# A change to a kernel

A Trainium2 kernel in raw Bass. Each change is traced through the code before it is run; then its result is given, and at the end why.

## The inputs

From the reference program:

~~~python
D_MODEL = 1024
BATCH = 1
SEQ = 1024
DEPTH = 2
DEC_BATCH = 8
DEC_SEQ = 4
PAST_LEN = 4096
PAGE_SIZE = 128
D_HEAD = 64
H_SB = 8
H_DSA = 8
KV_DSA = 2
H_IDX = 8
D_IDX = 64
DSA_TOPK = 256
Q_BLOCK = 128
ROPE_THETA = 10000.0
RK_N = 64
RK_H = D_MODEL // RK_N
RK_DECAY_LORA = 64
RK_AAA_LORA = 64
RK_GATE_LORA = 160
RK_GN_EPS = 64e-5
D_FF = 2816
CONV_W = 3
NORM_EPS = 1e-6
N_ATT_LAYERS = (DEPTH + 1) // 2
N_RWKV_LAYERS = DEPTH // 2
ATT_WIDTH = (H_SB + H_DSA) * D_HEAD
SPLIT_SIZES = (H_SB * D_HEAD, H_SB * D_HEAD, H_SB * D_HEAD,
               H_DSA * D_HEAD, KV_DSA * D_HEAD, KV_DSA * D_HEAD,
               H_IDX * D_IDX, D_IDX, H_IDX)
SPLIT_POINTS = [int(s) for s in np.cumsum(SPLIT_SIZES)[:-1]]
ATT_IN = int(sum(SPLIT_SIZES))
kernel_name = 'sb_dsa_rwkv7_convffn_step'
~~~

The reference program's inputs, by name, type and shape:

~~~text
x_prompt: float32 [1, 1024, 1024]
x_sample: float32 [8, 4, 1024]
cache_sb_k: float32 [1, 320, 128, 8, 64]
cache_sb_v: float32 [1, 320, 128, 8, 64]
cache_dsa_k: float32 [1, 320, 128, 2, 64]
cache_dsa_v: float32 [1, 320, 128, 2, 64]
cache_idx_k: float32 [1, 320, 128, 64]
page_table: int32 [8, 32]
state_wkv: float32 [1, 8, 16, 64, 64]
state_shift: float32 [1, 8, 1024]
state_ffn_conv: float32 [2, 8, 2, 5632]
norm_mix_pre: float32 [2, 1024]
norm_mix_post: float32 [2, 1024]
norm_ffn_pre: float32 [2, 1024]
norm_ffn_post: float32 [2, 1024]
att_w_in: float32 [1, 1024, 2888]
att_w_out: float32 [1, 1024, 1024]
rk_mix: float32 [1, 6, 1024]
rk_w_r: float32 [1, 1024, 1024]
rk_w_k: float32 [1, 1024, 1024]
rk_w_v: float32 [1, 1024, 1024]
rk_w_o: float32 [1, 1024, 1024]
rk_w0: float32 [1, 1024]
rk_w1: float32 [1, 1024, 64]
rk_w2: float32 [1, 64, 1024]
rk_a0: float32 [1, 1024]
rk_a1: float32 [1, 1024, 64]
rk_a2: float32 [1, 64, 1024]
rk_g1: float32 [1, 1024, 160]
rk_g2: float32 [1, 160, 1024]
rk_k_k: float32 [1, 1024]
rk_k_a: float32 [1, 1024]
rk_r_k: float32 [1, 16, 64]
rk_ln_w: float32 [1, 1024]
rk_ln_b: float32 [1, 1024]
ffn_w_up: float32 [2, 1024, 5632]
ffn_conv_w: float32 [2, 3, 5632]
ffn_conv_b: float32 [2, 5632]
ffn_w_down: float32 [2, 2816, 1024]
~~~

## The kernel

This version passes the check below. Parts that the changes do not touch are left out, as marked.

~~~python
from contextlib import ExitStack
import concourse.bass as bass
from concourse import mybir
F32 = mybir.dt.float32
BF16 = mybir.dt.bfloat16
I32 = mybir.dt.int32
ACT = mybir.ActivationFunctionType
ALU = mybir.AluOpType
AX = mybir.AxisListType
P = 128
D = 1024
KD = D // P
SEQ = 1024
NT = SEQ // P
NB, NQ = 8, 4
NS = NB * NQ
T = SEQ + NS
NCH = 3
CW = T // NCH
PAST = 4096
PAGE = 128
NPG = PAST // PAGE
DH = 64
HP = 4
# ... lines 25 to 28 left out
TOPK = 256
LOW = -3e38
OFF_KA, OFF_VA, OFF_QB, OFF_KB, OFF_VB, OFF_QI, OFF_KI, OFF_WI = 512, 1024, 1536, 2048, 2176, 2304, 2816, 2880
class Link:
    def __init__(self, eng, sem):
        self.eng, self.sem, self.base, self.n, self.start = eng, sem, 0, 0, 0
    def __call__(self, ins):
        ins.then_inc(self.sem, 1)
        self.n += 1
        self.eng.wait_ge(self.sem, self.base + self.n)
    def enter(self, i, per):
        self.start = self.base + self.n
        self.base, self.n = i * per + self.start, 0
    def leave(self, times, per):
        assert self.n == per, (self.n, per)
        self.base, self.n = self.start + times * per, 0
class Stage:
# ... lines 46 to 50 left out
    def sb(self, name, shape, dt=F32):
        return self.ctx.enter_context(self.nc.sbuf_tensor(f"{self.name}_{name}", shape, dt))
    def ps(self, name, shape, dt=F32):
        return self.ctx.enter_context(self.nc.psum_tensor(f"{self.name}_{name}", shape, dt))
    def sem(self, name):
        s = self.nc.alloc_semaphore(f"{self.name}_{name}")
        self.sems.append(s)
        return s
    def block(self):
        return self.ctx.enter_context(self.nc.Block())
# ... lines 61 to 72 left out
        made = s.sem("made")
        block = s.block()
# ... lines 75 to 100 left out
        tp = [s.ps(f"tp{i}", [P, KD, P]) for i in range(2)]
        loaded, turned, copied, saved = s.sem("loaded"), s.sem("turned"), s.sem("copied"), s.sem("saved")
        block = s.block()
# ... lines 104 to 126 left out
def stage_norm(nc, K, name, src, gain, dst, residual=None, square=None):
# ... lines 128 to 133 left out
        loaded, squared_a, squared_v, summed, rooted, inverted, scaled, added = (s.sem(x) for x in (
            "loaded", "squared_a", "squared_v", "summed", "rooted", "inverted", "scaled", "added"))
        block = s.block()
# ... lines 137 to 185 left out
        cos, sin, half = (free[:, i, :] for i in range(3))
        acc = [s.ps(f"acc{u}", [P, NCH, 512]) for u in range(2)]
        w_loaded = [s.sem(f"w_loaded{u}") for u in range(2)]
        tables, product, taken, steps = s.sem("tables"), s.sem("product"), s.sem("taken"), s.sem("steps")
        block = s.block()
# ... lines 191 to 282 left out
        row = [s.sb(f"row{i}", [P, 3, 512]) for i in range(2)]
        tp = [s.ps(f"tp{i}", [P, 3, 512]) for i in range(2)]
        turned, taken, stored, stepped = s.sem("turned"), s.sem("taken"), [s.sem(f"stored{i}") for i in range(2)], s.sem("stepped")
        block = s.block()
# ... lines 287 to 334 left out
CHOOSING = [qt for qt in range(NT) if (qt + 1) * P > TOPK]
CHOSEN_EARLY = CHOOSING
def index_scores(A, qt):
    at = sum((t + 1) * P for t in CHOOSING if t < qt)
# ... lines 339 to 345 left out
        block = s.block()
# ... lines 347 to 382 left out
def stage_stick_prompt(nc, K, A, oT):
    steps = [(qc, lt, par) for qc in range(2) for lt in range(qc * 4 + 3, -1, -1) for par in range(2)]
# ... lines 385 to 388 left out
        qc, lt, _ = steps[j]
        return max(lt - qc * 4, 0) * P
    B = 4
    with Stage(nc, "stick") as s:
        kst, qst = s.sb("kst", [P, SEQ]), s.sb("qst", [P, SEQ])
        capped, expd, sp_, wgt = (s.sb(x, [P, B, 512]) for x in ("capped", "expd", "softplus", "weight"))
        later = s.sb("later", [P, 2, B, 512])
        o_sb = s.sb("o_sb", [P, 512])
        best, passed = s.sb("best", [P, 8]), s.sem("passed")
# ... lines 398 to 404 left out
        block = s.block()
# ... lines 406 to 417 left out
                def scores(j):
                    qc, lt, par = steps[j]
                    c = col0(j)
                    pe.wait_ge(w_ready, n * i + j + 1)
                    h = slice(par * DH, par * DH + DH)
                    pe.matmul(z[j % B][:, c:512], kst[h, lt * P:(lt + 1) * P], qst[h, qc * 512 + c:qc * 512 + 512],
                              start=True, stop=False, skip_group_check=True).then_inc(z_ready, 1)
# ... lines 425 to 434 left out
                def output(j):
                    qc, lt, par = steps[j]
                    if j == first[qc]:
                        pe.wait_ge(o_copied, 2 * i + qc + 1)
                        pe.matmul(o[qc][:, :], K.zeros16[:, 0:P], K.zeros16[:, :], start=True, stop=False,
                                  skip_group_check=True)
                    if j in diag:
                        pe.wait_ge(w_masked, len(diag) * i + diag.index(j) + 1)
                    else:
                        pe.wait_ge(w_ready, n * i + j + 1 + B)
                    for q in range(col0(j) // P, 4):
                        last = pe.matmul(o[qc][:, q * P + par * DH:q * P + par * DH + DH], wgt[:, j % B, q * P:(q + 1) * P],
                                         A.vtok[:, lt, bass.ds(i * P + par * DH, DH)], start=False, stop=False,
                                         skip_group_check=True)
                    last.then_inc(w_used, 1)
# ... lines 450 to 490 left out
        def _(dve):
            dve.sem_inc(o_copied, 2)
            link = Link(dve, chain)
            sums = [j for j in range(n) if steps[j][1] > 0]
            rounds = [qt for _ in range(TOPK // 8 // HP) for qt in CHOSEN_EARLY]
            per = len(diag) + 2 * len(rounds)
            with dve.Fori(0, HP) as i:
                link.enter(i, per)
                for m in range(n + 3):
                    for qt in rounds[len(rounds) * m // (n + 3):len(rounds) * (m + 1) // (n + 3)]:
                        score = index_scores(A, qt)
# ... lines 502 to 523 left out
                    qc, lt, par = steps[j]
                    c = col0(j)
                    dve.wait_ge(ln_r, n * i + j + 1)
                    soft = sp_[:, j % B, c:512]
# ... lines 528 to 532 left out
                    if j in sums:
                        k = j // 2
                        new = later[:, par, (k + 1) % B, :]
# ... lines 536 to 544 left out
def stage_sparse_prompt(nc, K, A, oT):
    units = [(qt, h) for qt in range(NT) for h in range(8)]
    H = len(units)
    with Stage(nc, "sparse") as s:
        bias = s.sb("bias", [P, SEQ])
        best = s.sb("best", [P, 8])
        masked, prob, probT = ([s.sb(f"{x}{i}", [P, SEQ]) for i in range(2)] for x in ("masked", "prob", "probT"))
# ... lines 552 to 555 left out
        turned_ps = s.ps("turned", [P, 1024])
# ... lines 557 to 561 left out
        block = s.block()
# ... lines 563 to 567 left out
        def _(pe):
# ... lines 569 to 585 left out
            def output(j):
                qt, h = units[j]
                pe.wait_ge(p_taken, j + 1)
                if h == 0 and qt > 0:
                    pe.wait_ge(scaled, qt)
                for l in range(qt + 1):
                    last = pe.matmul(o[:, h * DH:(h + 1) * DH], probT[j % 2][:, l * P:(l + 1) * P],
                                     A.vtok[:, l, 512 + (h % 2) * DH:512 + (h % 2) * DH + DH], start=(l == 0), stop=(l == qt))
                last.then_inc(o_ready, 1)
                if h == 7:
                    pe.wait_ge(scaled, qt + 1)
                    if qt > 0:
                        pe.wait_ge(o_taken, qt)
                    for r in range(HP):
                        last = pe.transpose(oTp[:, r * P:(r + 1) * P], o_sb[:, r * P:(r + 1) * P], K.ident[:, :])
                    last.then_inc(o_turned, 1)
            for j in range(H):
# ... lines 603 to 605 left out
                if j >= 2:
                    output(j - 2)
            turn(H - 1)
            output(H - 2)
            output(H - 1)
        @block.scalar
        def _(act):
            act.preload_act_table_set("natural_log_exp_and_others")
            def take(j):
# ... lines 615 to 617 left out
                if j >= 2:
                    act.wait_ge(o_ready, j - 1)
                act.activation(probT[j % 2][:, 0:w], turned_ps[:, 0:w], ACT.Copy).then_inc(p_taken, 1)
            def finish(qt):
                act.wait_ge(o_turned, qt + 1)
                act.activation(oT[:, HP:2 * HP, qt * P:(qt + 1) * P], oTp[:, :].rearrange("p (r q) -> p r q", r=HP),
                               ACT.Copy).then_inc(o_taken, 1)
            for j, (qt, h) in enumerate(units):
# ... lines 626 to 629 left out
                act.activation(prob[j % 2][:, 0:w], masked[j % 2][:, 0:w], ACT.Exp, bias=negtop[j % 4][:, 0:1],
                               scale=DH ** -0.5, accum_out=total[qt % 2][:, h:h + 1]).then_inc(expd, 1)
# ... lines 632 to 638 left out
        def _(dve):
            link = Link(dve, chain)
            def normalise(qt):
                dve.wait_ge(expd, 8 * qt + 8)
                link(dve.reciprocal(inv[qt % 2][:, :], total[qt % 2][:, :]))
                dve.wait_ge(o_ready, 8 * qt + 8)
                if qt > 0:
                    dve.wait_ge(o_turned, qt)
                dve.tensor_tensor(o_sb[:, :].rearrange("p (h d) -> p h d", h=8), o[:, :].rearrange("p (h d) -> p h d", h=8),
                                  inv[qt % 2][:, :].unsqueeze(2).to_broadcast([P, 8, DH]), ALU.mult).then_inc(scaled, 1)
            for j, (qt, h) in enumerate(units):
                w = width(qt)
                if h == 0 and qt in CHOOSING:
                    score = index_scores(A, qt)
                    for _ in range(0 if qt in CHOSEN_EARLY else TOPK // 8):
                        link(dve.max(best[:, :], score))
                        link(dve.match_replace(score, best[:, :], score, LOW))
                    link(dve.tensor_scalar(bias[:, 0:w], score, LOW / 2, FILL, ALU.is_gt, ALU.mult))
                    link(dve.tensor_tensor(bias[:, w - P:w], bias[:, w - P:w], K.causal[:, :], ALU.add))
                if h == 0 and width(qt) <= TOPK:
                    link(dve.memset(bias[:, 0:w], 0.0))
                    link(dve.tensor_tensor(bias[:, w - P:w], bias[:, w - P:w], K.causal[:, :], ALU.add))
                dve.wait_ge(product, j + 1)
                if j >= 2:
                    dve.wait_ge(expd, j - 1)
                dve.tensor_tensor_reduce(masked[j % 2][:, 0:w], prod[j % 2][:, 0:w], bias[:, 0:w], 1.0, FILL, ALU.add, ALU.max,
                                         top[j % 4][:, :]).then_inc(masked_r, 1)
                dve.wait_ge(masked_r, j + 1)
                dve.tensor_scalar(negtop[j % 4][:, :], top[j % 4][:, :], -(DH ** -0.5), None, ALU.mult).then_inc(negated, 1)
                if h == 1 and qt > 0:
                    normalise(qt - 1)
            normalise(NT - 1)
def page_numbers(nc, eng, pages, at, n, n_pool):
    _, values = nc.values_load_multi_w_load_instructions(
        pages[0:1, bass.ds(at, n)], engines=[eng.engine], min_val=0, max_val=n_pool - 1,
# ... lines 674 to 901 stand in the diff
    NC = NPG // G
    CH = G * PAGE
    ic = I.cache_idx_k[0]
    n_pool = ic.shape[0]
    NR = 3
    order = [(c, b) for c in range(NC) for b in range(NB)]
    with Stage(nc, "sindex") as s:
        pages = s.sb("pages", [1, NB * NPG], I32)
        score = A.score
        ring = s.sb("ring", [P, NR, G, DH])
        kT = s.sb("kT", [P, 2, CH])
        relu = s.sb("relu", [P, 2, CH])
        qi = s.sb("qi", [DH, NB, 8, NQ])
        wi8, pick8, pick4 = s.sb("wi8", [8, NS]), s.sb("pick8", [8, 8, NQ]), s.sb("pick4", [NQ, 8, NQ])
        wall, same = s.sb("wall", [NS, NS]), A.same
        wsel = s.sb("wsel", [P, 2, NS])
        tp = [s.ps(f"tp{i}", [P, 512]) for i in range(2)]
        prod = [s.ps(f"prod{i}", [P, 512]) for i in range(2)]
        acc = [s.ps(f"acc{i}", [P, 512]) for i in range(2)]
        misc = s.ps("misc", [P, 512])
        (table, built, laid, small, small_taken, steps, turned, copied, product, relued, chunk_done, chunk_taken) = (
            s.sem(x) for x in ("table", "built", "laid", "small", "small_taken", "steps", "turned", "copied", "product",
                               "relued", "chunk_done", "chunk_taken"))
        arrived = [s.sem(f"arrived{i}") for i in range(NR)]
        block = s.block()
        N = len(order)
        @block.sync
        def _(sp):
            sp.dma_start(pages[:, :], I.page_table.rearrange("(o b) n -> o (b n)", o=1)).then_inc(table, 16)
            sp.wait_ge(table, 16)
            def load(n, b, c, cache, width, free):
                if free is not None:
                    sp.wait_ge(*free)
                numbers = page_numbers(nc, sp, pages, b * NPG + c * G, G, n_pool)
                for u in range(G):
                    sp.dma_start(ring[:, n % NR, u, 0:width], cache[bass.ds(numbers[u], 1)].rearrange("o p n -> p (o n)"))\
                      .then_inc(arrived[n % NR], 16)
            for n, (c, b) in enumerate(order):
                load(n, b, c, ic, DH, (turned, n - NR + 1) if n >= NR else None)
        @block.gpsimd
        def _(pool):
            for t in (pick8, pick4):
                pool.memset(t[:], 1.0).then_inc(built, 1)
            pool.memset(wsel[:], 0.0).then_inc(built, 1)
            pool.wait_ge(built, 3)
            for t, pattern, mul in ((pick8, [[-1, 8], [0, NQ]], 1), (pick4, [[0, 8], [-1, NQ]], 1)):
                pool.affine_select(out=t[:], in_=t[:], compare_op=ALU.is_equal, fill=0.0, base=0, pattern=pattern,
                                   channel_multiplier=mul).then_inc(built, 1)
        @block.tensor
        def _(pe):
            pe.wait_ge(built, 5)
            pe.transpose(misc[0:8, 0:NS], A.wtok[0:NS, NT, :], K.ident[0:NS, 0:NS]).then_inc(small, 1)
# ... lines 954 to 960 left out
            pe.wait_ge(laid, 1)
            def turn(n, width):
                pe.wait_ge(arrived[n % NR], 16 * G * (n // NR + 1))
                if n >= 2:
                    pe.wait_ge(copied, n - 1)
                for u in range(G):
                    last = pe.transpose(tp[n % 2][0:width, u * P:(u + 1) * P], ring[:, n % NR, u, 0:width], K.ident[:, :])
                last.then_inc(turned, 1)
            def index_product(n, b, keys, cols):
                if n >= 8 and n % 4 == 0:
                    pe.wait_ge(relued, n // 4 - 1)
                rows = slice(n % 4 * NS, (n % 4 + 1) * NS)
                pe.matmul(prod[n // 4 % 2][rows, 0:cols], qi[:, b, :, :].rearrange("p h q -> p (h q)"), keys,
                          start=True, stop=True).then_inc(product, 1)
            def index_sum(r, cols):
                c, half = r // 2, r % 2
# ... lines 977 to 1041 left out
def stage_sparse_sample(nc, K, A, I, O, oT):
    L = PAST + NQ
    G = 4
    NC = NPG // G
    CH = G * PAGE
    kc = I.cache_dsa_k[0].rearrange("n p g d -> n p (g d)")
    vc = I.cache_dsa_v[0].rearrange("n p g d -> n p (g d)")
    n_pool = kc.shape[0]
    NR = 3
    order = [(c, b) for c in range(NC) for b in range(NB)]
    with Stage(nc, "ssparse") as s:
        pages = s.sb("pages", [1, NB * NPG], I32)
# ... lines 1054 to 1056 left out
        ring = spare[:, 0:NR * G * P].rearrange("p (r u n) -> p r u n", r=NR, u=G)
        kT = s.sb("kT", [P, 2, CH])
        biasc = s.sb("biasc", [NS, 2, CH])
        qd = s.sb("qd", [P, NB, 2, HP, NQ])
        rep = s.sb("rep", [NS, NB, 8, NQ])
        vnew = spare[0:NQ, NR * G * P:(NR * G + NB) * P].rearrange("p (b n) -> p b n", b=NB)
        top, negtop, total, inv = (s.sb(x, [P, 2]) for x in ("top", "negtop", "total", "inv"))
        o_sb = s.sb("o_sb", [P, P])
        tp = [s.ps(f"tp{i}", [P, 512]) for i in range(2)]
# ... lines 1066 to 1072 left out
        arrived = [s.sem(f"arrived{i}") for i in range(NR)]
        block = s.block()
        N = len(order)
        @block.sync
        def _(sp):
# ... lines 1078 to 1080 left out
            def load(n, b, c, cache, width, free):
                if free is not None:
                    sp.wait_ge(*free)
                numbers = page_numbers(nc, sp, pages, b * NPG + c * G, G, n_pool)
                for u in range(G):
                    sp.dma_start(ring[:, n % NR, u, 0:width], cache[bass.ds(numbers[u], 1)].rearrange("o p n -> p (o n)"))\
                      .then_inc(arrived[n % NR], 16)
            for n, (c, b) in enumerate(order):
                load(n, b, c, kc, P, (turned, n - NR + 1) if n >= NR else None)
            for m in range(N):
                hb, c, b4 = m // (NC * 4), m % (NC * 4) // 4, m % 4
# ... lines 1092 to 1094 left out
        def _(pool):
# ... lines 1096 to 1098 left out
            pool.affine_select(out=rep[:], in_=rep[:], compare_op=ALU.is_equal, fill=0.0, base=0,
                               pattern=[[-NQ, NB], [0, 8], [-1, NQ]], channel_multiplier=1).then_inc(built, 1)
# ... lines 1101 to 1275 left out
def stage_linear(nc, K, name, src, kt, loads, n, dst, lead=None):
# ... lines 1277 to 1285 left out
        block = s.block()
# ... lines 1287 to 1326 left out
def attention_out_loads(w):
    W = w[0:HP * P].rearrange("(k p) n -> p k n", p=P)
    S = w[HP * P:].rearrange("(g r d) n -> g d r n", g=2, r=HP)
# ... lines 1330 to 1335 left out
        rows = s.sb("rows", [M, 4, P])
        tp = s.ps("tp", [P, 4, M])
        tq = s.ps("tq", [P, 2, 512])
        loaded, turned, taken = s.sem("loaded"), s.sem("turned"), s.sem("taken")
        block = s.block()
# ... lines 1341 to 1370 left out
        product, evacuated, conved, gelued, steps, zeroed = (s.sem(x) for x in (
            "product", "evacuated", "conved", "gelued", "steps", "zeroed"))
        block = s.block()
# ... lines 1374 to 1438 left out
        tp = [s.ps(f"tp{i}", [18, 4, P]) for i in range(2)]
        turned, taken, stored = s.sem("turned"), s.sem("taken"), s.sem("stored")
        block = s.block()
# ... lines 1442 to 1478 left out
        block = s.block()
# ... lines 1480 to 1485 left out
        rows = s.sb("rows", [P, 2, D])
        tp = [s.ps(f"tp{i}", [P, KD, P]) for i in range(2)]
        turned, taken = s.sem("turned"), s.sem("taken")
        stored = [s.sem(f"stored{i}") for i in range(2)]
        block = s.block()
# ... lines 1491 to 1517 left out
VECTORS = ("mix0", "mix1", "mix2", "mix3", "mix4", "mix5", "w0", "a0", "k_k", "k_a", "r_k", "ln_w", "ln_b")
CHUNK = 64
# ... lines 1520 to 1529 left out
        rows = s.sb("rows", [n_vec * KD, P])
# ... lines 1531 to 1533 left out
        tp = s.ps("tp", [P, n_vec * KD])
        tq = s.ps("tq", [P, KD, NB])
        tr = s.ps("tr", [1 + NB, KD, P])
        loaded, turned, taken, picked, stored = (s.sem(x) for x in ("loaded", "turned", "taken", "picked", "stored"))
        block = s.block()
        src = [I.rk_mix[0][j] for j in range(6)] + [x[0] for x in (I.rk_w0, I.rk_a0, I.rk_k_k, I.rk_k_a)]
# ... lines 1540 to 1572 left out
        block = s.block()
# ... lines 1574 to 1591 left out
        block = s.block()
# ... lines 1593 to 1639 left out
        rows = s.sb("rows", [NS, D])
        tp = s.ps("tp", [NS, KD, P])
        turned, taken, stored = s.sem("turned"), s.sem("taken"), s.sem("stored")
        block = s.block()
# ... lines 1644 to 1664 left out
        squared, summed, rooted, steps, filled = (s.sem(x) for x in ("squared", "summed", "rooted", "steps", "filled"))
        block = s.block()
# ... lines 1667 to 1704 left out
def stage_recurrence(nc, K, S, O, y):
    H = 16
    HG = 4
    with Stage(nc, "scan") as s:
        r, rate, kk, bb, kf, v = (s.sb(x, [P, KD, P]) for x in ("r", "rate", "kk", "bb", "kf", "v"))
        L, before, after, minus = (s.sb(x, [P, KD, P]) for x in ("L", "exp_before", "exp_after", "exp_minus"))
        AR = s.sb("AR", [P, KD, 2, P])
        BF = s.sb("BF", [P, 2, KD, P])
# ... lines 1713 to 1730 left out
        block = s.block()
# ... lines 1732 to 1975 left out
        st = s.sb("state", [P, DH, DH])
# ... lines 1977 to 1983 left out
        loaded, exped, steps, stored, vk_made, out_made = (s.sem(x) for x in (
            "loaded", "exped", "steps", "stored", "vk_made", "out_made"))
        block = s.block()
# ... lines 1987 to 2042 left out
        rows = s.sb("rows", [NS, D])
        tp = s.ps("tp", [P, KD, NS])
        loaded, turned, taken = s.sem("loaded"), s.sem("turned"), s.sem("taken")
        block = s.block()
# ... lines 2047 to 2060 left out
    VR, VW, VB = (VECTORS.index(x) for x in ("r_k", "ln_w", "ln_b"))
# ... lines 2062 to 2067 left out
        steps, product, rooted, filled, used = s.sem("steps"), s.sem("product"), s.sem("rooted"), s.sem("filled"), s.sem("used")
        loaded = [s.sem(f"loaded{i}") for i in range(2)]
        asked = s.sem("asked")
        block = s.block()
# ... lines 2072 to 2127 left out
    S.new = {n: nc.dram_tensor(f"s_{n}_new", (NS, D), F32).ap() for n in ("r", "rate", "kk", "bb", "kf", "v")}
# ... lines 2129 to 2164 left out
    def sb(c, name, shape, dt=F32):
        return c.enter_context(nc.sbuf_tensor(name, shape, dt))
    with ctx:
        K.ones, K.ident = sb(ctx, "ones", [P, P]), sb(ctx, "ident", [P, P])
        K.eps = sb(ctx, "eps", [P, 1])
        K.x_save = nc.dram_tensor("x_save", (P, KD, T), F32).ap()
        oT = sb(ctx, "oT", [P, KD, T])
        with ExitStack() as att:
            K.negones, K.tri, K.before, K.bound, K.causal = (
                sb(att, n, [P, P]) for n in ("negones", "tri", "before", "bound", "causal"))
            K.one = sb(att, "one", [P, 1])
            K.zeros16 = sb(att, "zeros16", [P, 512], BF16)
# ... lines 2177 to 2179 left out
            A.qa, A.ka, A.qb, A.qi = (sb(att, n, [P, HP, T]) for n in ("qa", "ka", "qb", "qi"))
# ... lines 2181 to 2183 left out
            A.vtok = sb(att, "vtok", [P, NT, 640])
# ... lines 2185 to 2191 left out
            with nc.sbuf_tensor("scores", [P, sum((qt + 1) * P for qt in CHOOSING)], F32) as A.scores:
# ... lines 2193 to 2243 left out
    I, O, K = Names(), Names(), Names()
# ... lines 2245 to 2248 left out
     I.rk_r_k, I.rk_ln_w, I.rk_ln_b, I.ffn_w_up, I.ffn_conv_w, I.ffn_conv_b, I.ffn_w_down) = (aps[n] for n in NAMES)
# ... lines 2250 to 2255 left out
~~~

## The check

Each version is built for the chip and then run in the instruction-level simulator with its race detector on. The run must end, and the outputs must be finite and agree with the reference within bounds. A version can fail by a data race, a semaphore race, a deadlock, NaN or inf, wrong values, a read of memory that it has not written, or a refusal by the build. The simulator fills memory that was never written with NaN and refuses most reads of bytes that still belong to an earlier tile.

## Change 1, to the kernel above

~~~diff
--- before.py
+++ after.py
@@ -674,228 +674,284 @@
         skip_runtime_bounds_check_because="the load that the page number addresses has its own check against the cache's end")
     return values
 def stage_stick_sample(nc, K, A, I, O, oT):
-    NP1 = NPG + 1
-    G = 8
-    NG = NPG // G
-    C = 32
+    CP = 2
+    CK = CP * PAGE
+    NC = NPG // CP
+    PP = 4 * CP
+    KR, VR = 12, 8
+    ROWS = 32
     kc = I.cache_sb_k[0].rearrange("n p h d -> n p (h d)")
     vc = I.cache_sb_v[0].rearrange("n p h d -> n p (h d)")
     n_pool = kc.shape[0]
+    steps = []
+    for half in range(2):
+        steps.append((half, None, None))
+        steps += [(half, c, half * NC + NC - 1 - c) for c in range(NC - 1, -1, -1)]
+    paged = [j for j, st in enumerate(steps) if st[1] is not None]
+    n_pages = NB * NPG
     with Stage(nc, "sstick") as s:
-        pages = s.sb("pages", [1, NB * NPG], I32)
-        kring, vring = s.sb("kring", [P, G, 512]), s.sb("vring", [P, G, 512])
-        kT = s.sb("kT", [P, 2, 512])
-        knew, vnew = s.sb("knew", [P, HP, P]), s.sb("vnew", [P, 512])
-        q, qnow = s.sb("q", [P, HP, NB, 8]), s.sb("qnow", [P, HP, 8])
-        new_q = s.sem("new_q")
-        ok, bound = s.sb("ok", [P, C]), s.sb("bound", [P, C])
-        soft, expd, later, wgt = (s.sb(x, [P, NP1 * C]) for x in ("soft", "expd", "later", "wgt"))
-        z = s.ps("z", [P, 3 * 512])
-        tp = [s.ps(f"tp{i}", [P, 512]) for i in range(2)]
-        o, o2 = s.ps("o", [P, 512]), s.ps("o2", [P, 512])
-        osb = s.sb("osb", [C, 512])
+        pages = s.sb("pages", [1, n_pages], I32)
+        kring = s.sb("kring", [P, KR, 512])
+        vring = A.qi[:, :, :].rearrange("p t n -> p (t n)")[:, 0:VR * 512].rearrange("p (r n) -> p r n", r=VR)
+        kT = s.sb("kT", [P, 2, HP, 4, CK])
+        qd = s.sb("qd", [P, 2, HP, 4, ROWS])
+        vnew = s.sb("vnew", [4 * NQ, 2, 512])
+        expd, soft, later, wgt = (s.sb(x, [P, 2, CK]) for x in ("expd", "soft", "later", "wgt"))
+        wT = s.sb("wT", [P, 2, CP, P])
+        osb = A.vtok[:, :, :].rearrange("p t n -> p (t n)")[:, 4608:5120]
+        ok, bound = s.sb("ok", [P, 4 * NQ]), s.sb("bound", [P, 4 * NQ])
+        row, at_row, col, at_col = s.sb("row", [P, 2], I32), s.sb("at_row", [P, 2]), s.sb("col", [P, 2, 4 * NQ], I32), s.sb("at_col", [P, 2, 4 * NQ])
         best, score = s.sb("best", [NS, 8]), A.score[:, 0:PAST + NQ]
-        o_copied, o_turned, passed, pe_passed = (s.sem(x) for x in ("o_copied", "o_turned", "passed", "pe_passed"))
-        (table, made, qmade, v_used, turned, new_k, new_v, z_ready, capped, exp_r, ln_r, sp_ready, masked, later_r,
-         summed, w_ready, w_masked, o_ready, o_taken, steps) = (s.sem(x) for x in (
-             "table", "made", "qmade", "v_used", "turned", "new_k", "new_v", "z_ready", "capped", "exp", "ln",
-             "sp_ready", "masked", "later", "summed", "w_ready", "w_masked", "o_ready", "o_taken", "steps"))
-        scored = s.sem("scored")
-        evac = [s.sem(f"evac{i}") for i in range(2)]
-        k_in = [s.sem(f"k_in{i}") for i in range(G)]
-        v_in = [s.sem(f"v_in{i}") for i in range(G)]
-        block = s.block()
-        banks = [(0, 512), (512, 1024), (1024, NP1 * C)]
+        tp = [s.ps(f"tp{i}", [P, 512]) for i in range(3)]
+        z = [s.ps(f"z{i}", [P, 512]) for i in range(2)]
+        wtp = s.ps("wtp", [P, 512])
+        o = [s.ps(f"o{i}", [P, 512]) for i in range(2)]
+        (table, new_v, numbered, built, laid, turned, kt_ready, scored, capped, exped, lned, softed, masked, summed, x_ready,
+         w_ready, w_bounded, w_turned, wt_ready, valued, o_done, o_copied, o_turned, o_taken, chosen) = (s.sem(x) for x in (
+             "table", "new_v", "numbered", "built", "laid", "turned", "kt_ready", "scored", "capped", "exped", "lned", "softed",
+             "masked", "summed", "x_ready", "w_ready", "w_bounded", "w_turned", "wt_ready", "valued", "o_done", "o_copied",
+             "o_turned", "o_taken", "chosen"))
+        k_in = [s.sem(f"k_in{i}") for i in range(KR)]
+        v_in = [s.sem(f"v_in{i}") for i in range(VR)]
+        block = s.block()
+        def cols(j):
+            return 4 * NQ if steps[j][1] is None else CK
         @block.sync
         def _(sp):
-            sp.dma_start(pages[:, :], I.page_table.rearrange("(o b) n -> o (b n)", o=1)).then_inc(table, 16)
-            sp.wait_ge(table, 16)
-            def load(b, cache, ring, used, arrived):
-                with sp.Fori(0, NG) as g:
-                    numbers = page_numbers(nc, sp, pages, b * NPG + g * G, G, n_pool)
-                    for u in range(G):
-                        sp.wait_ge(used, b * NPG + g * G + u + 1)
-                        sp.dma_start(ring[:, u, :], cache[bass.ds(numbers[u], 1)].rearrange("o p n -> p (o n)"))\
-                            .then_inc(arrived[u], 16)
-            def new_values(b):
-                sp.wait_ge(o_taken, b + 1)
-                sp.dma_start(vnew[0:NQ, :], O.sb_v_s[0][bass.ds(b, 1)].rearrange("o t h d -> (o t) (h d)")).then_inc(new_v, 16)
-            load(0, kc, kring, turned, k_in)
-            with sp.Fori(1, NB) as b:
-                load(b, kc, kring, turned, k_in)
-                load(b - 1, vc, vring, v_used, v_in)
-                sp.wait_ge(made, 7)
-                new_values(b - 1)
-            load(NB - 1, vc, vring, v_used, v_in)
-            new_values(NB - 1)
+            with nc.allow_non_contiguous_dma(reason="1 KiB of page numbers, in the order of the loads"):
+                for b in range(NB):
+                    half, b4 = b // 4, b % 4
+                    dst = pages[0:1, half * 4 * NPG:(half + 1) * 4 * NPG].rearrange("o (m b) -> o m b", b=4)[:, :, b4]
+                    sp.dma_start(dst, I.page_table[b:b + 1, :]).then_inc(table, 16)
+            for half in range(2):
+                sp.dma_start(vnew[:, half, :], O.sb_v_s[0][half * 4:half * 4 + 4].rearrange("b t h d -> (b t) (h d)")).then_inc(new_v, 16)
+            sp.wait_ge(table, 16 * NB)
+            k_numbers, v_numbers = {}, {}
+            def numbers(p):
+                half, c, _ = steps[paged[p]]
+                return page_numbers(nc, sp, pages, half * 4 * NPG + c * PP, PP, n_pool)
+            def load_k(t):
+                if t % PP == 0:
+                    k_numbers[t // PP] = numbers(t // PP)
+                if t >= KR:
+                    sp.wait_ge(turned, t - KR + 1)
+                number = k_numbers[t // PP][t % PP]
+                sp.dma_start(kring[:, t % KR, :], kc[bass.ds(number, 1)].rearrange("o p n -> p (o n)")).then_inc(k_in[t % KR], 16)
+            def load_v(t):
+                if t % PP == 0:
+                    v_numbers[t // PP] = numbers(t // PP)
+                if t >= VR:
+                    sp.wait_ge(valued, t - VR + 1)
+                number = v_numbers[t // PP][t % PP]
+                sp.dma_start(vring[:, t % VR, :], vc[bass.ds(number, 1)].rearrange("o p n -> p (o n)")).then_inc(v_in[t % VR], 16)
+            for t in range(KR):
+                load_k(t)
+            for t in range(n_pages):
+                if t + KR < n_pages:
+                    load_k(t + KR)
+                load_v(t)
         @block.gpsimd
         def _(pool):
-            pool.memset(knew[:, :, :], 0.0).then_inc(made, 1)
-            pool.memset(vnew[:, :], 0.0).then_inc(made, 1)
-            pool.memset(q[:, :, :, :], 0.0).then_inc(made, 1)
-            pool.memset(ok[:, :], 1.0).then_inc(made, 1)
-            pool.memset(bound[:, :], 3e38).then_inc(made, 1)
-            pool.wait_ge(made, 5)
-            for m in (ok, bound):
-                v = m[:, :].rearrange("p (h q) -> p h q", q=NQ)
-                pool.affine_select(out=v, in_=v, compare_op=ALU.is_gt, fill=0.0, base=0, pattern=[[0, 8], [1, NQ]],
-                                   channel_multiplier=-1).then_inc(made, 1)
-            with pool.Fori(0, NB) as b:
-                pool.wait_ge(w_ready, b + 1)
-                pool.wait_ge(qmade, 8)
-                pool.tensor_copy(qnow[:, :, :], q[:, :, bass.ds(b, 1), :].rearrange("p f o n -> p f (o n)")).then_inc(new_q, 1)
-                pool.tensor_copy(knew[:, :, 0:NQ], A.ka[:, :, bass.ds(SEQ + b * NQ, NQ)]).then_inc(new_k, 1)
+            pool.memset(qd[:], 0.0).then_inc(built, 1)
+            pool.iota(row[:, 0:1], [[0, 1]], base=0, channel_multiplier=1).then_inc(built, 1)
+            pool.iota(row[:, 1:2], [[0, 1]], base=0, channel_multiplier=1).then_inc(built, 1)
+            pool.iota(col[:, 0, :].rearrange("p (b t) -> p b t", t=NQ), [[1, 4], [0, NQ]], base=0, channel_multiplier=0).then_inc(built, 1)
+            pool.iota(col[:, 1, :].rearrange("p (b t) -> p b t", t=NQ), [[0, 4], [1, NQ]], base=0, channel_multiplier=0).then_inc(built, 1)
         @block.tensor
         def _(pe):
-            pe.sem_inc(turned, G)
-            pe.sem_inc(v_used, G)
-            pe.sem_inc(scored, 2)
-            pe.wait_ge(qmade, 8)
-            def keys(b):
-                pe.wait_ge(w_ready, b + 1)
-                for c0, c1 in banks:
-                    pe.matmul(z[:, c0:c1], K.zeros16[:, 0:P], K.zeros16[:, 0:c1 - c0], start=True, stop=False,
-                              skip_group_check=True)
-                def score(k, page, f):
-                    at = page * C + f * 8
-                    return pe.matmul(z[:, at:at + 8], k, qnow[:, f, :], start=False, stop=False, skip_group_check=True)
-                pe.wait_ge(new_q, b + 1)
-                for page in range(NPG + 2):
-                    side = page % 2
-                    pe.wait_ge(evac[side], b * (NPG // 2) + page // 2 + 1)
-                    if page < NPG:
-                        pe.wait_ge(k_in[page % G], 16 * (b * NG + page // G + 1))
-                        for f in range(HP):
-                            last = pe.transpose(tp[side][:, f * P:(f + 1) * P], kring[:, page % G, f * P:(f + 1) * P], K.ident[:, :])
-                        last.then_inc(turned, 1)
-                    if page >= 2:
-                        for f in range(HP):
-                            last = score(kT[:, side, f * P:(f + 1) * P], page - 2, f)
-                        last.then_inc(scored, 1)
-                pe.wait_ge(new_k, b + 1)
+            pe.wait_ge(laid, 8)
+            def turn_pages(j):
+                p = paged.index(j)
+                for i in range(PP):
+                    t = p * PP + i
+                    pe.wait_ge(k_in[t % KR], 16 * (t // KR + 1))
+                    if t >= 3:
+                        pe.wait_ge(kt_ready, t - 2)
+                    for f in range(HP):
+                        last = pe.transpose(tp[t % 3][:, f * P:(f + 1) * P], kring[:, t % KR, f * P:(f + 1) * P], K.ident[:, :])
+                    last.then_inc(turned, 1)
+            def scores(j):
+                half, c, _ = steps[j]
+                if c is not None:
+                    pe.wait_ge(kt_ready, PP * (paged.index(j) + 1))
+                if j >= 2:
+                    pe.wait_ge(x_ready, j - 1)
                 for f in range(HP):
-                    last = score(knew[:, f, :], NPG, f)
-                last.then_inc(z_ready, 1)
-            def sums(b):
-                pe.wait_ge(later_r, b + 1)
-                for c0, c1 in banks:
-                    last = pe.matmul(z[:, c0:c1], K.tri[:, :], soft[:, c0:c1], start=False, stop=True, skip_group_check=True)
-                    if c0 < NPG * C:
-                        last = pe.matmul(z[:, c0:c1], K.negones[:, :], later[:, c0 + C:c1 + C], start=False, stop=True,
+                    if c is None:
+                        new = A.ka[:, f, SEQ + half * 4 * NQ:SEQ + (half + 1) * 4 * NQ]
+                        last = pe.matmul(z[j % 2][:, 0:4 * NQ], qd[:, half, f].rearrange("p b r -> p (b r)"), new, start=f == 0, stop=f == HP - 1,
                                          skip_group_check=True)
-                last.then_inc(summed, 1)
-            def values(b):
-                pe.wait_ge(o_taken, b + 1)
-                pe.wait_ge(w_masked, b + 1)
-                for page in range(NPG):
-                    pe.wait_ge(v_in[page % G], 16 * (b * NG + page // G + 1))
-                    pe.matmul(o[0:C, :], wgt[:, page * C:(page + 1) * C], vring[:, page % G, :], start=page == 0, stop=False)\
-                      .then_inc(v_used, 1)
-                pe.wait_ge(new_v, 16 * (b + 1))
-                pe.matmul(o[0:C, :], wgt[:, NPG * C:NP1 * C], vnew[:, :], start=False, stop=True).then_inc(o_ready, 1)
-                pe.wait_ge(o_copied, b + 1)
-                pe.sem_inc(pe_passed, 1)
-                for f in range(HP):
-                    last = pe.transpose(o2[:, f * C:(f + 1) * C], osb[:, f * P:(f + 1) * P], K.ident[0:C, 0:C])
-                last.then_inc(o_turned, 1)
-            keys(0)
-            sums(0)
-            with pe.Fori(1, NB) as b:
-                keys(b)
-                values(b - 1)
-                sums(b)
-            values(NB - 1)
+                        continue
+                    for b in range(4):
+                        last = pe.matmul(z[j % 2][b * ROWS:(b + 1) * ROWS, 0:CK], qd[:, half, f, b, :],
+                                         kT[:, paged.index(j) % 2, f, b, :], start=f == 0, stop=f == HP - 1, skip_group_check=True)
+                last.then_inc(scored, 1)
+            def turn_weights(j):
+                n = cols(j)
+                if steps[j][1] is None:
+                    pe.wait_ge(w_bounded, steps[j][0] + 1)
+                else:
+                    pe.wait_ge(w_ready, j + 1)
+                if j >= 1:
+                    pe.wait_ge(wt_ready, j)
+                for u in range(0, n, P):
+                    w = min(P, n - u)
+                    last = pe.transpose(wtp[0:w, u:u + P], wgt[:, j % 2, u:u + w], K.ident[:, :])
+                last.then_inc(w_turned, 1)
+            def values(j):
+                half, c, _ = steps[j]
+                pe.wait_ge(wt_ready, j + 1)
+                if c is None:
+                    pe.wait_ge(new_v, 32)
+                    pe.matmul(o[half][:, :], wT[0:4 * NQ, j % 2, 0, :], vnew[:, half, :], start=True, stop=False, skip_group_check=True)
+                    return
+                p = paged.index(j)
+                for u in range(CP):
+                    for b in range(4):
+                        t = p * PP + u * 4 + b
+                        pe.wait_ge(v_in[t % VR], 16 * (t // VR + 1))
+                        last = pe.matmul(o[half][b * ROWS:(b + 1) * ROWS, :], wT[:, j % 2, u, b * ROWS:(b + 1) * ROWS], vring[:, t % VR, :],
+                                         start=False, stop=c == 0 and u == CP - 1, skip_group_check=True)
+                        last.then_inc(valued, 1)
+                if c == 0:
+                    pe.wait_ge(o_copied, half + 1)
+                    for f in range(HP):
+                        last = pe.transpose(o[half][:, f * P:(f + 1) * P], osb[:, f * P:(f + 1) * P], K.ident[:, :])
+                    last.then_inc(o_turned, 1)
+            for j in range(len(steps)):
+                if steps[j][1] is not None:
+                    turn_pages(j)
+                if j >= 1:
+                    turn_weights(j - 1)
+                scores(j)
+                if j >= 1:
+                    values(j - 1)
+            turn_weights(len(steps) - 1)
+            values(len(steps) - 1)
         @block.scalar
         def _(act):
             act.preload_act_table_set("natural_log_exp_and_others")
-            act.sem_inc(w_ready, 1)
-            act.sem_inc(evac[0], 1)
-            act.sem_inc(evac[1], 1)
-            def take_keys(b):
-                for page in range(NPG):
-                    side = page % 2
-                    act.wait_ge(turned, b * NPG + page + 1 + G)
-                    act.wait_ge(scored, b * NPG + page + 1)
-                    act.activation(kT[:, side, :], tp[side][:, :], ACT.Copy).then_inc(evac[side], 1)
-            def weights(b):
-                act.wait_ge(summed, b + 1)
-                act.activation(wgt[:, 0:1024], z[:, 0:1024], ACT.Exp)
-                act.activation(wgt[:, 1024:NP1 * C], z[:, 1024:NP1 * C], ACT.Exp).then_inc(w_ready, 1)
-            def softplus(b):
-                act.wait_ge(capped, b + 1)
-                act.activation(expd[:, :], soft[:, :], ACT.Exp).then_inc(exp_r, 1)
-                act.wait_ge(exp_r, b + 1)
-                act.activation(expd[:, :], expd[:, :], ACT.Ln, bias=K.one[:, 0:1]).then_inc(ln_r, 1)
-            take_keys(0)
-            softplus(0)
-            act.wait_ge(summed, 1)
-            weights(0)
-            with act.Fori(1, NB) as b:
-                take_keys(b)
-                softplus(b)
-                weights(b)
+            def take_keys(j):
+                p = paged.index(j)
+                for i in range(PP):
+                    t = p * PP + i
+                    act.wait_ge(turned, t + 1)
+                    if i == 0 and p >= 2:
+                        act.wait_ge(scored, paged[p - 2] + 1)
+                    act.activation(kT[:, p % 2, :, i % 4, (i // 4) * P:(i // 4 + 1) * P], tp[t % 3][:, :].rearrange("p (f n) -> p f n", f=HP),
+                                   ACT.Copy).then_inc(kt_ready, 1)
+            def softplus(j):
+                n = cols(j)
+                act.wait_ge(capped, j + 1)
+                act.activation(expd[:, j % 2, 0:n], expd[:, j % 2, 0:n], ACT.Exp).then_inc(exped, 1)
+                act.wait_ge(exped, j + 1)
+                act.activation(expd[:, j % 2, 0:n], expd[:, j % 2, 0:n], ACT.Ln, bias=K.one[:, 0:1]).then_inc(lned, 1)
+            def weights(j):
+                n = cols(j)
+                act.wait_ge(x_ready, j + 1)
+                act.activation(wgt[:, j % 2, 0:n], wgt[:, j % 2, 0:n], ACT.Exp).then_inc(w_ready, 1)
+            take_keys(paged[0])
+            for j in range(len(steps)):
+                softplus(j)
+                ahead = j + 1 < len(steps) and steps[j + 1][1] is not None and j + 1 != paged[0]
+                if ahead:
+                    p = paged.index(j + 1)
+                    for i in range(PP):
+                        t = p * PP + i
+                        act.wait_ge(turned, t + 1)
+                        if i == 0 and p >= 2:
+                            act.wait_ge(scored, paged[p - 2] + 1)
+                        act.activation(kT[:, p % 2, :, i % 4, (i // 4) * P:(i // 4 + 1) * P],
+                                       tp[t % 3][:, :].rearrange("p (f n) -> p f n", f=HP), ACT.Copy).then_inc(kt_ready, 1)
+                        if i == 3:
+                            weights(j)
+                else:
+                    weights(j)
         @block.vector
         def _(dve):
-            dve.sem_inc(o_taken, 1)
-            link = Link(dve, steps)
-            shifts = (1, 2, 4, 8, 16, 32)
-            ROUNDS = TOPK // 8 // NB
-            PER = len(shifts) + 2 * ROUNDS
-            def choose():
-                for _ in range(ROUNDS):
-                    dve.sem_inc(passed, 1)
-                    link(dve.max(best[:, :], score))
-                    dve.sem_inc(passed, 1)
-                    link(dve.match_replace(score, best[:, :], score, LOW))
-            def chain(b):
-                dve.wait_ge(z_ready, b + 1)
-                dve.tensor_scalar(soft[:, :], z[:, 0:NP1 * C], 40.0, None, ALU.min).then_inc(capped, 1)
-                dve.wait_ge(ln_r, b + 1)
-                link(dve.tensor_tensor(soft[:, :], expd[:, :], z[:, 0:NP1 * C], ALU.max))
-                dve.tensor_tensor(soft[:, NPG * C:], soft[:, NPG * C:], ok[:, :], ALU.mult).then_inc(masked, 1)
-                dve.wait_ge(masked, b + 1)
-                src = soft
-                for m, sh in enumerate(shifts):
-                    w = (NP1 - sh) * C
-                    if m == 0:
-                        dve.tensor_copy(later[:, w:NP1 * C], soft[:, w:NP1 * C])
-                    op = dve.tensor_tensor(later[:, 0:w], src[:, 0:w], src[:, sh * C:NP1 * C], ALU.add)
-                    src = later
-                    if m == len(shifts) - 1:
-                        op.then_inc(later_r, 1)
-                    else:
-                        link(op)
-            def mask_new(b):
-                v = wgt[:, NPG * C:]
-                dve.wait_ge(w_ready, b + 2)
-                dve.tensor_tensor(v, v, bound[:, :], ALU.min).then_inc(w_masked, 1)
-            def output(b):
-                dve.wait_ge(o_ready, b + 1)
-                dve.tensor_copy(osb[:, :], o[0:C, :]).then_inc(o_copied, 1)
-                dve.wait_ge(o_turned, b + 1)
+            link = Link(dve, chosen)
+            dve.wait_ge(built, 5)
+            dve.tensor_scalar(row[:, 0:1], row[:, 0:1], 5, None, ALU.logical_shift_right).then_inc(numbered, 1)
+            dve.tensor_scalar(row[:, 1:2], row[:, 1:2], NQ - 1, None, ALU.bitwise_and).then_inc(numbered, 1)
+            dve.tensor_copy(at_col[:, :, :], col[:, :, :]).then_inc(numbered, 1)
+            dve.wait_ge(numbered, 3)
+            dve.tensor_copy(at_row[:, :], row[:, :]).then_inc(numbered, 1)
+            dve.wait_ge(numbered, 4)
+            dve.tensor_scalar(ok[:, :], at_col[:, 0, :], at_row[:, 0:1], None, ALU.is_equal).then_inc(numbered, 1)
+            dve.tensor_scalar(bound[:, :], at_col[:, 1, :], at_row[:, 1:2], None, ALU.is_lt).then_inc(numbered, 1)
+            dve.wait_ge(numbered, 6)
+            dve.tensor_tensor(ok[:, :], ok[:, :], bound[:, :], ALU.mult).then_inc(numbered, 1)
+            dve.wait_ge(numbered, 7)
+            dve.tensor_scalar(bound[:, :], ok[:, :], 3e38, None, ALU.mult).then_inc(numbered, 1)
+            for par in range(2):
+                rows = slice(par * DH, par * DH + DH)
+                for f in range(HP):
+                    h = 2 * f + par
+                    dve.tensor_copy(qd[rows, :, f, :, h * NQ:(h + 1) * NQ], A.qa[rows, f, SEQ:T].rearrange("p (a b t) -> p a b t", a=2, t=NQ))\
+                       .then_inc(laid, 1)
+            dve.wait_ge(numbered, 8)
+            def cap(j):
+                n = cols(j)
+                dve.wait_ge(scored, j + 1)
+                if j >= 2:
+                    dve.wait_ge(softed, j - 1)
+                dve.tensor_scalar(expd[:, j % 2, 0:n], z[j % 2][:, 0:n], 40.0, None, ALU.min).then_inc(capped, 1)
+            def chain(j):
+                half, c, _ = steps[j]
+                n = cols(j)
+                dve.wait_ge(lned, j + 1)
+                dve.tensor_tensor(soft[:, j % 2, 0:n], expd[:, j % 2, 0:n], z[j % 2][:, 0:n], ALU.max).then_inc(softed, 1)
+                dve.wait_ge(softed, j + 1)
+                if c is None:
+                    dve.tensor_tensor(soft[:, j % 2, 0:n], soft[:, j % 2, 0:n], ok[:, :], ALU.mult).then_inc(masked, 1)
+                    dve.wait_ge(masked, half + 1)
+                    carry = 0.0
+                else:
+                    carry = later[:, (j - 1) % 2, 0:1]
+                backwards = soft[:, j % 2, 0:n][:, ::-1]
+                dve.tensor_tensor_scan(later[:, j % 2, 0:n][:, ::-1], backwards, backwards, carry, ALU.add, ALU.max).then_inc(summed, 1)
+                dve.wait_ge(summed, j + 1)
+                if j >= 2:
+                    dve.wait_ge(w_turned, j - 1)
+                dve.tensor_tensor(wgt[:, j % 2, 0:n], z[j % 2][:, 0:n], later[:, j % 2, 0:n], ALU.subtract).then_inc(x_ready, 1)
+                if c is None:
+                    dve.wait_ge(w_ready, j + 1)
+                    dve.tensor_tensor(wgt[:, j % 2, 0:n], wgt[:, j % 2, 0:n], bound[:, :], ALU.min).then_inc(w_bounded, 1)
+            def take_weights(j):
+                n = cols(j)
+                dve.wait_ge(w_turned, j + 1)
+                if j >= 2 and steps[j - 2][1] is not None:
+                    dve.wait_ge(valued, PP * (paged.index(j - 2) + 1))
+                if steps[j][1] is None:
+                    dve.tensor_copy(wT[0:n, j % 2, 0, :], wtp[0:n, 0:P]).then_inc(wt_ready, 1)
+                else:
+                    dve.tensor_copy(wT[:, j % 2, :, :], wtp[:, 0:CP * P].rearrange("p (u n) -> p u n", u=CP)).then_inc(wt_ready, 1)
+            def output(half):
+                dve.wait_ge(valued, PP * NC * (half + 1))
+                dve.tensor_copy(osb, o[half][:, :]).then_inc(o_copied, 1)
+                dve.wait_ge(o_turned, half + 1)
                 for par in range(2):
                     rows = slice(par * DH, par * DH + DH)
                     for f in range(HP):
-                        at = f * C + f * 8 + par * NQ
-                        last = dve.tensor_copy(oT[rows, f, bass.ds(SEQ + b * NQ, NQ)], o2[rows, at:at + NQ])
-                last.then_inc(o_taken, 1)
-            dve.wait_ge(made, 7)
-            for par in range(2):
-                rows = slice(par * DH, par * DH + DH)
-                for f in range(HP):
-                    dve.tensor_copy(q[rows, f, :, par * NQ:par * NQ + NQ],
-                                     A.qa[rows, f, SEQ:T].rearrange("p (b t) -> p b t", t=NQ)).then_inc(qmade, 1)
-            choose()
-            chain(0)
-            mask_new(0)
-            with dve.Fori(1, NB) as b:
-                link.enter(b - 1, PER)
-                choose()
-                chain(b)
-                output(b - 1)
-                mask_new(b)
-                link.leave(NB - 1, PER)
-            output(NB - 1)
+                        at = (2 * f + par) * NQ
+                        src = o[half][rows, f * P:(f + 1) * P].rearrange("p (b x) -> p b x", b=4)[:, :, at:at + NQ]
+                        dst = oT[rows, f, SEQ + half * 4 * NQ:SEQ + (half + 1) * 4 * NQ].rearrange("p (b t) -> p b t", t=NQ)
+                        dve.tensor_copy(dst, src).then_inc(o_taken, 1)
+            def choose():
+                link(dve.max(best[:, :], score))
+                link(dve.match_replace(score, best[:, :], score, LOW))
+            for j in range(len(steps)):
+                cap(j)
+                if j >= 1:
+                    take_weights(j - 1)
+                if steps[j][1] is not None:
+                    choose()
+                chain(j)
+                if j == NC + 2:
+                    output(0)
+            take_weights(len(steps) - 1)
+            output(1)
+            dve.wait_ge(o_taken, 16)
 def stage_index_sample(nc, K, A, I):
     L = PAST + NQ
     G = 4
~~~

### Trace

1. The diff hunk by hunk; everything is inside `stage_stick_sample`.
   - Constants: `CP=2`, `CK=256`, `NC=16`, `PP=8`, `KR=12`, `VR=8`. `steps` holds 2 × (1 new + 16 paged) = 34 entries.
   - Buffers: `kring`, `kT`, `qd`, `vnew`, two-slot `expd/soft/later/wgt`, `wT`. `vring` lies over `A.qi`, and `osb` over `A.vtok`.
   - PSUM: `tp` 3, `z` 2, `wtp` 1, `o` 2.
   - Sync: page table in load order, K and V loads on `k_in`, `v_in`, throttled by `turned`, `valued`.
   - GpSimd: one memset and four iotas on `built`.
   - TensorE: `turn_pages`, `scores`, `turn_weights`, `values`, ordered per step.
   - ScalarE: key copies, softplus, exponentials.
   - VectorE: masks, `qd`, `cap`, `chain` with a scan, `take_weights`, `output`, `choose`.

2. Space. PSUM is 3 + 2 + 1 + 2 = 8 one-bank tensors, exactly the eight banks. The listed stage tensors come to about 77 KB per partition, against about 62 KB before. Lines 2177 to 2191 are partly left out, so no SBUF total can be formed. `vring` needs 8 × 512 = 4096 of the 4 × 1056 = 4224 elements of `A.qi`; `osb` ends at 5120 = 8 × 640. Both fit. The stage order and the place of `A.score` are in omitted lines, so whether these aliases hurt another stage is not decidable here.

3. Page numbers. `numbers(p)` reads from `half*4*NPG + c*PP`. The table is laid as (half, page, b), so 8 entries are pages 2c and 2c+1 for four batches. Tile i therefore has batch `i%4` and page `i//4`, matching `kT[:, p % 2, :, i % 4, (i // 4) * P:...]`. The indexing agrees.

4. Masks. Row = b·32 + h·4 + q. `row >> 5` gives b and `row & 3` gives q. `ok` is batch equality times t < q, the same strict rule as the removed `affine_select`. The four iotas and the memset are awaited by `dve.wait_ge(built, 5)`, so `qd` is zeroed before the eight copies on `laid`. PE waits for `laid` 8.

5. Accumulation in `z`. For a paged step, four matmuls write rows b·32 to b·32+31 with `start=f == 0`. Does one start clear another batch's bits? The Trainium skill's PSUM page makes the cleared region one bank × the quadrants written, and each batch owns one quadrant, so no. In `o[half]` the new-key matmul starts all four quadrants and the page matmuls accumulate.

6. Scan. `(soft + state) max soft` with nonnegative values is a running sum; the reversed views run it from the latest key. The carry is `later[:, (j - 1) % 2, 0:1]`, the total so far. `z - later` contains the key's own softplus, giving the log weight.

7. Slot reuse. `scores(j)` waits `x_ready >= j-1`, so step j-2's last read of `z` is finished. `cap(j)` waits `scored >= j+1`, which also puts the subtraction of step j-2 before `later`'s slot is rewritten. `wgt` is rewritten only after `w_turned >= j-1`; `wtp` only after `wt_ready >= j`. No unordered pair turns up.

8. Loads against consumers. `turn_pages` for p needs K tiles through 8p+7, issued at sync trip t = 8p-5. The V load before it, 8p-6, asks for `valued >= 8p-13`; PE has already reached 8p-8. `values` for page group p-1 needs V load 8p-1, preceded by K load 8p+11 asking `turned >= 8p`; PE has 8p+8. The steady state advances.

9. First trips on PE: j=0 does `scores(0)`. j=1 does `turn_pages(1)`, `turn_weights(0)`, `scores(1)`, `values(0)`. VectorE at j=0 does `cap(0)`, `chain(0)`; at j=1 `cap(1)`, `take_weights(0)`, `choose()`, `chain(1)`. `turn_weights(0)` needs `w_bounded` 1 from `chain(0)`, which needs only `scored` 1. `values(0)` needs `wt_ready` 1 from `take_weights(0)`, after `cap(1)`, which needs `scored` 2; PE raises that before `values(0)`. It proceeds.

10. The change of half. Steps 1 to 16 have c = 15 down to 0, so c == 0 at j = 16. Step 17 is the second half's new-key step, step 18 its first paged step.
    - PE at loop trip 17 runs `turn_weights(16)`, `scores(17)`, then `values(16)`. `scored` stands at 18.
    - `values(16)` has c == 0, half 0. After its eight matmuls `valued` is 128, and it executes `pe.wait_ge(o_copied, half + 1)`, a wait for `o_copied >= 1`.

    Who raises `o_copied`? Only `dve.tensor_copy(osb, o[half][:, :]).then_inc(o_copied, 1)` in `output`. The new code contains no initial `sem_inc` on it.

11. When does VectorE call `output(0)`? Its loop has `if j == NC + 2: output(0)`, that is j = 18, after `cap(18)`, `take_weights(17)`, `choose()` and `chain(18)`.
    - VectorE trip 17 finishes: `cap(17)` needs `scored` 18, present; `take_weights(16)` needs `w_turned` 17, present; `chain(17)` gets its `lned` and `w_ready` from ScalarE.
    - VectorE trip 18 begins with `cap(18)`: `dve.wait_ge(scored, j + 1)`, a wait for 19. The nineteenth increment is `scores(18)`, in PE's loop trip 18, after `values(16)` returns.

12. Can another path break the circle? PE stands at `o_copied >= 1` and cannot reach `scores(18)`. VectorE stands at `scored >= 19` and cannot reach `output(0)`. `scored` is raised only by PE, `o_copied` only by VectorE. ScalarE and sync raise neither. Each engine has its own single instruction stream, and TensorE's pull-ahead of weight loads does not carry it past a wait to complete later matmuls. Nothing else can satisfy either wait.

13. Second half, briefly. `values(33)` comes after the PE loop, and `output(1)` follows VectorE's loop, after `take_weights(33)`. That pair would meet; only the first half's placement is off by a trip.

14. Weighing. The circle at j = 17 and 18 is certain on every schedule and depends only on printed lines. Refusal for SBUF space remains possible because the persistent total is hidden. No race or wrong value was found before that point. The forecast is that TensorE waiting on `o_copied` and VectorE waiting on `scored` will hold each other for ever.

Verdict before the run: it deadlocks (chance of passing: 3 in 100).

### Result

The version deadlocked.

~~~text
DeadlockException: Deadlock detected!
simulate(): machine quiescent with 14 timeline(s) still parked — deadlock:
  Core 0: PE waits for DVE, DVE waits for ACT, ACT waits for PE.
  The program has branches, so an instruction said to be still to come may never run.
  Core 0: PE is stuck at I-13565 (Matmult, kernel.py:819): sstick_o_copied (Sem121) is 0 and must be >= 1. DVE I-16059 (TensorCopy, kernel.py:931) would add 1, but comes 12 instructions after I-16040, where DVE is stuck; 1 more instruction would add to it.
  Core 0: DVE is stuck at I-16040 (TensorTensor, kernel.py:919): sstick_w_ready (Sem115) is 17 and must be >= 18. ACT I-15361 (Activation, kernel.py:852) would add 1, but comes 5 instructions after I-15352, where ACT is stuck; 16 more instructions would add to it.
  Core 0: ACT is stuck at I-15352 (EventSemaphore, just before kernel.py:864): sstick_turned (Sem105) is 128 and must be >= 129. PE I-13574 (Matmult, kernel.py:771) would add 1, but comes 8 instructions aft
~~~

## Trying a fix

TensorE waits in `values(16)` for `sstick_o_copied` >= 1. VectorE is in `chain(17)`, where the new-key branch waits for `sstick_w_ready` >= 18 and has 17. ScalarE owes that count in `weights(17)`, but its `ahead` branch first copies tiles 128 to 131 and is stuck on `sstick_turned` >= 129. Tile 128 is turned in `turn_pages(18)`, which follows `values(16)`. The message is cut in its ScalarE line. The line at fault is `if j == NC + 2:`, placed after `chain(j)`. Step 11 has the late `output(0)`, but `chain(17)` already blocks, so `NC + 1` after `chain(j)` would still hang. The copy must follow `take_weights(16)`, which `values(16)` needs, and precede `chain(17)`. `output(1)` already follows `take_weights(33)`.

~~~diff
--- before.py
+++ after.py
@@ -947,7 +947,7 @@
                 if steps[j][1] is not None:
                     choose()
+                if j == NC + 1:
+                    output(0)
                 chain(j)
-                if j == NC + 2:
-                    output(0)
             take_weights(len(steps) - 1)
             output(1)
~~~

At j = 17, `cap(17)` and `take_weights(16)` let TensorE raise `valued` to 128. V load 127 follows K load 139, whose wait for `turned` 128 is met. `output(0)` then frees TensorE, tiles 128 to 131 turn, and `weights(17)` follows `chain(17)`'s subtraction. No count or buffer changes. The risk is a hidden second fault, such as the aliases over `A.qi` and `A.vtok` or wrong values in the second half. A pass is likely. Chance of passing: 84 in 100.

The patched version passed the check.

The run confirms that the move ends the deadlock and that outputs agree; the patched version was not run on a chip. It cures the fault and keeps the rewrite. It holds all of `chain(17)` back until `values(16)` and `output(0)` are done. "The copy must [...] precede `chain(17)`" is too strong: only its `w_ready` wait binds. Another mend would move TensorE's `o_copied` wait and transposes behind `turn_pages(18)`, with the copy after `chain(17)`.

## Why change 1 failed

The deciding rule comes from the code: each of the three queues stands at a wait, and the increment it lacks lies behind the wait of the next queue. The removed code kept this order: `output(b - 1)` stood before `mask_new(b)`, VectorE's wait for the weights, and `weights(b)` waited behind no keys of a later batch. The Trainium skill's TensorE page lets that engine pull only weight loads ahead, so a chip would hang too (not run).

The trace in hindsight. TensorE's stop (step 10) is right and decided the forecast, but VectorE's stop is not, and ScalarE is missing from the circle.

Step 11, "`chain(17)` gets its `lned` and `w_ready` from ScalarE": it never gets the `w_ready`. Steps 12 and 14 put VectorE at the `scored` wait of the next trip, which it does not reach. Step 13, "off by a trip": moving the call by one trip is not enough while it follows `chain`. Step 9, "needs only `scored` 1": `w_ready` 1 also needs `take_keys(1)`, hence `turned` 8. Step 8, "PE has 8p+8": at p = 16 in trip 17 it has 8p, which is just enough.

Step 2's doubts about space and aliases rested on left-out lines; the patched version keeps both the buffers and the aliases and passes.

To carry over. When one engine's software-pipelined loop waits for another's result, find the trip in which each engine issues its side, and follow every wait before the increment through third engines, above all at a boundary where look-ahead work is placed before the current step's output.
